# RMS-norm statistic of the two feed-forward blocks: sums of squares laid out as token rows, reciprocal root kept in `acc`, new row-wise spread

A Trainium2 kernel in raw Bass, reviewed for correctness before it was run.

## The reference

~~~python
import jax, jax.numpy as jnp
from jax import lax
import numpy as np
D_MODEL = 1024
BATCH = 1
SEQ = 512
DEPTH = 2
CHUNK = 64
D_FF = 2816
SSD_WIDTH = D_MODEL // 2
SSD_HEAD_DIM = 64
SSD_HEADS = SSD_WIDTH // SSD_HEAD_DIM
SSD_GROUPS = 2
SSD_STATE = 64
SSD_CONV = 4
SSD_CONV_DIM = SSD_WIDTH + 2 * SSD_GROUPS * SSD_STATE
HG_WIDTH = D_MODEL - SSD_WIDTH
HG_HEADS = 8
HG_VAL_HEAD = HG_WIDTH // HG_HEADS
HG_KEY_HEAD = 64
HG_KEY_DIM = HG_HEADS * HG_KEY_HEAD
HG_CHUNK = 16
D_MIX = SSD_WIDTH + HG_WIDTH
D_PROJ = SSD_WIDTH + SSD_CONV_DIM + SSD_HEADS + 2 * HG_KEY_DIM + 2 * HG_WIDTH
NORM_EPS = 1e-6
kernel_name = "hymba_ssd_hgrn2_macaron_trunk"
def rmsnorm(x, w):
    xf = x.astype(jnp.float32)
    xf = xf * lax.rsqrt(jnp.mean(xf * xf, axis=-1, keepdims=True) + NORM_EPS)
    return (xf * w.astype(jnp.float32)).astype(x.dtype)
def swiglu(h, w_gate, w_up, w_down):
    return (jax.nn.silu(h @ w_gate) * (h @ w_up)) @ w_down
def chunk_state_scan(decay, contrib):
    decay_t = jnp.moveaxis(decay, 1, 0)
    contrib_t = jnp.moveaxis(contrib, 1, 0)
    def step(state, inp):
        d, c = inp
        return d * state + c, state
    _, prev = lax.scan(step, jnp.zeros_like(contrib_t[0]), (decay_t, contrib_t))
    return jnp.moveaxis(prev, 0, 1)
def causal_depthwise_conv(u, w, b):
    L = u.shape[1]
    upad = jnp.pad(u, ((0, 0), (SSD_CONV - 1, 0), (0, 0)))
    out = sum(upad[:, k:k + L] * w[k] for k in range(SSD_CONV))
    return out + b
def ssd_mixer(z, xbc_raw, dt_raw, conv_w, conv_b, dt_bias, a_log, d_skip, norm_w):
    Bsz, L, _ = z.shape
    nc = L // CHUNK
    R = SSD_HEADS // SSD_GROUPS
    xbc = jax.nn.silu(causal_depthwise_conv(xbc_raw, conv_w, conv_b))
    xs, Bm, Cm = jnp.split(xbc, [SSD_WIDTH, SSD_WIDTH + SSD_GROUPS * SSD_STATE], axis=-1)
    dt = jax.nn.softplus(dt_raw + dt_bias)
    A = -jnp.exp(a_log).reshape(SSD_GROUPS, R)
    xs = xs.reshape(Bsz, nc, CHUNK, SSD_GROUPS, R, SSD_HEAD_DIM)
    Bm = Bm.reshape(Bsz, nc, CHUNK, SSD_GROUPS, SSD_STATE)
    Cm = Cm.reshape(Bsz, nc, CHUNK, SSD_GROUPS, SSD_STATE)
    dt = dt.reshape(Bsz, nc, CHUNK, SSD_GROUPS, R)
    x_dt = xs * dt[..., None]
    a_cum = jnp.cumsum(dt * A, axis=2)
    causal = jnp.tril(jnp.ones((CHUNK, CHUNK), dtype=bool))[None, None, :, :, None, None]
    seg = a_cum[:, :, :, None] - a_cum[:, :, None, :]
    decay_ts = jnp.where(causal, jnp.exp(jnp.where(causal, seg, 0.0)), 0.0)
    cb = jnp.einsum('bctgn,bcsgn->bctsg', Cm, Bm)
    y_intra = jnp.einsum('bctsg,bctsgr,bcsgrp->bctgrp', cb, decay_ts, x_dt)
    decay_end = jnp.exp(a_cum[:, :, -1:] - a_cum)
    contrib = jnp.einsum('bcsgn,bcsgr,bcsgrp->bcgrpn', Bm, decay_end, x_dt)
    chunk_decay = jnp.exp(a_cum[:, :, -1])[..., None, None]
    s_prev = chunk_state_scan(chunk_decay, contrib)
    y_inter = jnp.einsum('bctgn,bcgrpn,bctgr->bctgrp', Cm, s_prev, jnp.exp(a_cum))
    y = y_intra + y_inter + d_skip.reshape(SSD_GROUPS, R)[:, :, None] * xs
    y = y.reshape(Bsz, L, SSD_WIDTH) * jax.nn.silu(z)
    yg = y.reshape(Bsz, L, SSD_GROUPS, SSD_WIDTH // SSD_GROUPS)
    yg = yg * lax.rsqrt(jnp.mean(yg * yg, axis=-1, keepdims=True) + NORM_EPS)
    return yg.reshape(Bsz, L, SSD_WIDTH) * norm_w
def hgrn2_mixer(q_raw, f_raw, i_raw, g_raw, lb, norm_w):
    Bsz, L, _ = q_raw.shape
    nc = L // HG_CHUNK
    kshp = (Bsz, nc, HG_CHUNK, HG_HEADS, HG_KEY_HEAD)
    lbh = lb.reshape(HG_HEADS, HG_KEY_HEAD)
    a = f_raw.reshape(kshp)
    q = jax.nn.silu(q_raw).reshape(kshp)
    f = lbh + (1.0 - lbh) * jax.nn.sigmoid(a)
    logf = jnp.log(f)
    k = (1.0 - lbh) * jax.nn.sigmoid(-a)
    v = i_raw.reshape(Bsz, nc, HG_CHUNK, HG_HEADS, HG_VAL_HEAD)
    b = jnp.cumsum(logf, axis=2)
    b_last = b[:, :, -1:]
    b_ref = b[:, :, HG_CHUNK // 2 - 1:HG_CHUNK // 2]
    qe_rel = q * jnp.exp(b - b_ref)
    ke_rel = k * jnp.exp(b_ref - b)
    kd = k * jnp.exp(b_last - b)
    mask = jnp.tril(jnp.ones((HG_CHUNK, HG_CHUNK), dtype=bool))
    scores = jnp.einsum('bcthd,bcshd->bchts', qe_rel, ke_rel)
    scores = jnp.where(mask, scores, 0.0)
    o_intra = jnp.einsum('bchts,bcshv->bcthv', scores, v)
    contrib = jnp.einsum('bcshd,bcshv->bchdv', kd, v)
    decay = jnp.exp(b_last[:, :, 0])[..., None]
    s_prev = chunk_state_scan(decay, contrib)
    o_inter = jnp.einsum('bcthd,bchdv->bcthv', q * jnp.exp(b), s_prev)
    o = (o_intra + o_inter).reshape(Bsz, L, HG_HEADS, HG_VAL_HEAD)
    o = o * lax.rsqrt(jnp.mean(o * o, axis=-1, keepdims=True) + NORM_EPS) * norm_w
    o = o * jax.nn.silu(g_raw.reshape(Bsz, L, HG_HEADS, HG_VAL_HEAD))
    return o.reshape(Bsz, L, HG_WIDTH)
def setup_inputs(seed: int = 0) -> dict:
    key = jax.random.key(seed)
    ks = jax.random.split(key, 24)
    f32 = jnp.float32
    def nrm(k, shape, fan_in):
        return jax.random.normal(k, shape, f32) * (fan_in ** -0.5)
    def gain(k, shape):
        return 1.0 + 0.05 * jax.random.normal(k, shape, f32)
    u = jax.random.uniform(ks[11], (DEPTH, SSD_HEADS), f32)
    dt0 = jnp.exp(u * (jnp.log(0.1) - jnp.log(0.001)) + jnp.log(0.001))
    dt_bias = dt0 + jnp.log(-jnp.expm1(-dt0))
    return {
        "x": jax.random.normal(ks[0], (BATCH, SEQ, D_MODEL), f32),
        "ffn1_norm": gain(ks[1], (DEPTH, D_MODEL)),
        "ffn1_w_gate": nrm(ks[2], (DEPTH, D_MODEL, D_FF), D_MODEL),
        "ffn1_w_up": nrm(ks[3], (DEPTH, D_MODEL, D_FF), D_MODEL),
        "ffn1_w_down": nrm(ks[4], (DEPTH, D_FF, D_MODEL), D_FF),
        "mix_norm": gain(ks[5], (DEPTH, D_MODEL)),
        "w_in": nrm(ks[6], (DEPTH, D_MODEL, D_PROJ), D_MODEL),
        "ssd_conv_w": nrm(ks[7], (DEPTH, SSD_CONV, SSD_CONV_DIM), SSD_CONV),
        "ssd_conv_b": 0.02 * jax.random.normal(ks[8], (DEPTH, SSD_CONV_DIM), f32),
        "ssd_dt_bias": dt_bias,
        "ssd_a_log": jnp.log(jax.random.uniform(ks[9], (DEPTH, SSD_HEADS), f32, 1.0, 16.0)),
        "ssd_d": gain(ks[10], (DEPTH, SSD_HEADS)),
        "ssd_norm_w": gain(ks[12], (DEPTH, SSD_WIDTH)),
        "hg_lb_logits": 0.5 * jax.random.normal(ks[13], (DEPTH, HG_KEY_DIM), f32),
        "hg_norm_w": gain(ks[14], (DEPTH, HG_VAL_HEAD)),
        "w_out": nrm(ks[15], (DEPTH, D_MIX, D_MODEL), D_MIX),
        "ffn2_norm": gain(ks[16], (DEPTH, D_MODEL)),
        "ffn2_w_gate": nrm(ks[17], (DEPTH, D_MODEL, D_FF), D_MODEL),
        "ffn2_w_up": nrm(ks[18], (DEPTH, D_MODEL, D_FF), D_MODEL),
        "ffn2_w_down": nrm(ks[19], (DEPTH, D_FF, D_MODEL), D_FF),
        "final_norm": gain(ks[20], (D_MODEL,)),
    }
def reference(x, ffn1_norm, ffn1_w_gate, ffn1_w_up, ffn1_w_down, mix_norm, w_in,
              ssd_conv_w, ssd_conv_b, ssd_dt_bias, ssd_a_log, ssd_d, ssd_norm_w,
              hg_lb_logits, hg_norm_w, w_out, ffn2_norm, ffn2_w_gate, ffn2_w_up,
              ffn2_w_down, final_norm):
    f32 = jnp.float32
    lb_p = jax.nn.softmax(hg_lb_logits.astype(f32), axis=0)
    lower_bounds = jnp.cumsum(lb_p, axis=0) - lb_p[0]
    split_idx = list(np.cumsum([SSD_WIDTH, SSD_CONV_DIM, SSD_HEADS,
                                HG_KEY_DIM, HG_KEY_DIM, HG_WIDTH])[:])
    for l in range(DEPTH):
        x = x + 0.5 * swiglu(rmsnorm(x, ffn1_norm[l]), ffn1_w_gate[l], ffn1_w_up[l], ffn1_w_down[l])
        h = rmsnorm(x, mix_norm[l])
        proj = (h @ w_in[l]).astype(f32)
        z, xbc, dt_raw, q_raw, f_raw, i_raw, g_raw = jnp.split(proj, split_idx, axis=-1)
        y_ssd = ssd_mixer(z, xbc, dt_raw, ssd_conv_w[l].astype(f32), ssd_conv_b[l].astype(f32),
                          ssd_dt_bias[l].astype(f32), ssd_a_log[l].astype(f32),
                          ssd_d[l].astype(f32), ssd_norm_w[l].astype(f32))
        y_hg = hgrn2_mixer(q_raw, f_raw, i_raw, g_raw, lower_bounds[l], hg_norm_w[l].astype(f32))
        y = jnp.concatenate([y_ssd, y_hg], axis=-1).astype(x.dtype)
        x = x + y @ w_out[l]
        x = x + 0.5 * swiglu(rmsnorm(x, ffn2_norm[l]), ffn2_w_gate[l], ffn2_w_up[l], ffn2_w_down[l])
    return rmsnorm(x, final_norm)
_drawn_inputs = setup_inputs
def setup_inputs(seed=0):
    import zlib
    import numpy as np
    out = dict(_drawn_inputs(seed))
    spreads = {}
    factors = {'ssd_conv_b': 2.851}
    for name, (base, spread) in spreads.items():
        noise = np.random.default_rng([zlib.crc32(name.encode()), seed]).standard_normal(out[name].shape)
        drawn = base * np.exp(spread * noise) if base else spread * noise
        out[name] = __import__('jax').numpy.asarray(drawn.astype(out[name].dtype))
    for name, factor in factors.items():
        out[name] = (out[name] * factor).astype(out[name].dtype)
    return out
~~~

## The kernel before

This version passed the check below.

Parts that the change does not touch are left out, as marked.

~~~python
import numpy as np
import concourse.bass as bass
from concourse import mybir
from concourse.alu_op_type import AluOpType as ALU
from contextlib import ExitStack
F32 = mybir.dt.float32
F32R = mybir.dt.float32r
I32 = mybir.dt.int32
ACT = mybir.ActivationFunctionType
AX = mybir.AxisListType
P = 128
DEPTH = 2
T = 512
TC = T // P
D = 1024
KD = D // P
FF = 2816
NJ = FF // P
SSD_W = 512
GN = 128
NP = 4
HALF = 64
CH = 16
CT = P // CH
CREF = CH // 2 - 1
EPS = 1e-6
BIG = 8e37
MAGIC = float(0x5F3759DF - 2 ** 22 - 2 ** 30)
NS = 4
BW = KD * P
UP_BLOCKS = 2 * NJ
DN_PIECES = [(0, 8), (8, 15), (15, 22)]
DN_BLOCKS = KD * len(DN_PIECES)
PROJ = ([("f", 0), ("f", 1), ("f", 2), ("f", 3), ("q", 0)]
# ... lines 35 to 37 left out
NPROJ = len(PROJ)
AT = {kp: n for n, kp in enumerate(PROJ)}
TURNS = [None, AT["B", 0], AT["C", 0], AT["g", 0]]
SCORES = [AT["q", 1], AT["q", 2], AT["q", 3], AT["xs", 0]]
OUTS = [AT["B", 0], AT["C", 0], AT["g", 0], AT["z", 0]]
VALUES_AFTER = 4
VALUES = 4
PBLOCKS = []
# ... lines 46 to 53 left out
MIX_ROWS = NPROJ + VALUES
# ... lines 55 to 57 left out
W = FFN2 + UP_BLOCKS + DN_BLOCKS
assert W % NS == 0 and MIX0 % NS == 0 and FFN2 % NS == 0
LAST_BLOCK = {n: MIX0 + i for i, (n, _, _) in enumerate(PBLOCKS)}
VALUES0 = MIX0 + PBLOCKS.index((-1, 0, 2))
assert VALUES0 + VALUES - 1 == LAST_BLOCK[-1]
WN = 0
CW = WN + 3 * KD
CB = CW + 6 * 4
SN = CB + 6
DC = SN + NP
HN = DC + NP
DTB = HN + 1
NEGA = DTB + 8
NIN = NEGA + 8
LB = NIN
OLB = LB + NP
NCOL = OLB + NP
CONV_B, CONV_C = 4, 5
LW = BW // 2
OUT_PIECES = [(half, c) for half in range(2) for c in range(TC)]
OUT_BANKS = (0, 1, 2, 3, 4, 5, 7, 6)
OUT_FRONT, OUT_BACK = (1, 2, 5, 7), (3, 4, 6, 8)
TANHS = ([("q", 0), ("q", 1), ("cv", "B"), ("q", 2), ("cv", "C"), ("q", 3), ("g", 0)]
         + [x for p in range(NP) for x in (("cv", p), ("z", p))] + [("g", 1), ("g", 2), ("g", 3)])
DVE_STEPS = 163
CONVS = ["B", "C", 0, 1, 2, 3]
# ... lines 84 to 88 left out
class Steps:
    def __init__(self, eng, sem):
        self.eng, self.sem, self.base, self.n = eng, sem, 0, 0
    def did(self, ins):
        ins.then_inc(self.sem, 1)
        self.n += 1
    def settle(self):
        self.eng.wait_ge(self.sem, self.base + self.n)
def trunk_kernel(nc, x_cols, cols, first_norm, logits, lead, up1, dn1, mix, dt_in, up2, dn2, out):
    ctx = ExitStack()
    with ctx:
        def sb(name, shape, dt=F32, at=ctx):
            return at.enter_context(nc.sbuf_tensor(name, shape, dt))
        def ev(name, per=0, before=0, credit=0):
            return Event(ctx.enter_context(nc.semaphore(name)), per, before, credit)
# ... lines 104 to 118 left out
        ROW = 4 * T
# ... lines 120 to 126 left out
        REGION = S0 + 62 * 1024
# ... lines 128 to 204 left out
        ps = ctx.enter_context(nc.psum_tensor("ps", [P, 8, T], F32))
# ... lines 206 to 211 left out
        DOWN, NORM = 4, 6
        MIXED = (4, 5, 1, 2, 4, 5, 7, 6)
# ... lines 214 to 246 left out
        dve_step = ctx.enter_context(nc.semaphore("dve_step"))
# ... lines 248 to 373 left out
        def _(pool):
            def made(ins, n):
                ins.then_inc(consts.sem, 1)
                pool.wait_ge(consts.sem, n)
            made(pool.memset(ident[:], 0.0), 1)
# ... lines 379 to 408 left out
        def _(act):
# ... lines 410 to 413 left out
            def squares(l, k):
                act.wait_ge(x_sum.sem, x_sum.upto(l, k - 1))
                act.activation(sq[:], x[:, k % KD, :], ACT.Square).then_inc(x_sq.sem, 1)
            def residual(l, k, gain, sum_first=False):
# ... lines 418 to 442 left out
            with act.Fori(0, DEPTH) as l:
# ... lines 444 to 659 left out
                ffn(1, FFN2, 2 * KD, WN + 2 * KD)
            act.wait_ge(norm_sum.sem, norm_sum.upto(DEPTH, 0))
            act.activation(rt[:], bank(NORM)[:, 0:TC], ACT.Ln, scale=1.0 / D, bias=first[:, 0:1])\
               .then_inc(last_log.sem, 1)
            act.wait_ge(last_log.sem, 1)
            act.activation(rt[:], rt[:], ACT.Exp, scale=-0.5).then_inc(last_exp.sem, 1)
            act.wait_ge(norm_rms.sem, norm_rms.upto(DEPTH, 0))
            for c in range(TC):
                act.wait_ge(out_turned.sem, OUT_FRONT[c])
                act.activation(stage[:, c, 0:T], bank(OUT_BANKS[c]), ACT.Copy,
                               scale=rt[:, c:c + 1]).then_inc(out_act.sem, 1)
        @block.vector
        def _(dve):
            own = Steps(dve, dve_step)
            did, settle = own.did, own.settle
            tt, ts, stt = dve.tensor_tensor, dve.tensor_scalar, dve.scalar_tensor_tensor
            def rsqrt(e, rms, bk, at, n, scale):
                src, minus_half, tmp = (bank(bk)[:, at + i * n:at + i * n + n] for i in range(3))
                did(ts(minus_half, src, -0.5 * scale, -0.5 * EPS, ALU.mult, ALU.add))
                settle()
                did(ts(rms[:].bitcast(I32), minus_half.bitcast(I32), -0.5, MAGIC, ALU.mult, ALU.add))
                for step in range(3):
                    settle()
                    did(tt(tmp, minus_half, rms[:], ALU.mult))
                    settle()
                    did(tt(tmp, tmp, rms[:], ALU.mult))
                    settle()
                    ins = stt(rms[:], tmp, 1.5, rms[:], ALU.add, ALU.mult)
                    if step < 2:
                        did(ins)
                    else:
                        ins.then_inc(e.sem, 1)
            def residual(l, k, gain, update, sum_first=False):
                update(k % KD).then_inc(x_tile.sem, 1)
                if sum_first:
                    sum_of_squares(l, k)
                low_part(l, k, gain)
                if not sum_first:
                    sum_of_squares(l, k)
            def low_part(l, k, gain):
                m = k % KD
                dve.wait_ge(x_high.sem, x_high.upto(l, k))
                stt(hlo[:, m, :], x[:, m, :], gain, hhi[:, m, :].bitcast(F32), ALU.mult, ALU.subtract)\
                    .then_inc(x_low.sem, 1)
            def sum_of_squares(l, k):
                m = k % KD
                dve.wait_ge(x_sq.sem, x_sq.upto(l, k))
                if m == 0:
                    dve.tensor_copy(acc[:], sq[:]).then_inc(x_sum.sem, 1)
                else:
                    dve.wait_ge(x_sum.sem, x_sum.upto(l, k - 1))
                    tt(acc[:], acc[:], sq[:], ALU.add).then_inc(x_sum.sem, 1)
            def norm(l, ph):
                dve.wait_ge(norm_sum.sem, norm_sum.upto(l, ph))
                rsqrt(norm_rms, rt, NORM, 0, TC, 1.0 / D)
            def norm_copy(l, ph):
                dve.wait_ge(norm_spread.sem, norm_spread.upto(l, ph))
                did(dve.tensor_copy(r[:], bank(NORM)))
            for e, n in ((g_out, 2), (u_out, 2), (proj_out, 3), (x_tile, 2), (tanh_used, 2)):
                for _ in range(n):
                    dve.sem_inc(e.sem, 1)
            dve.wait_ge(consts.sem, 10)
            did(tt(pick2[:], ident[0:40, 0:8], ident[0:40, 32:40], ALU.add))
            did(tt(sel[:], ident[:, 0:8], ident[:, 32:40], ALU.add))
            for i in (64, 96):
                settle()
                did(tt(sel[:], sel[:], ident[:, i:i + 8], ALU.add))
            def lead_low(m):
                q, part = m % NS, slice(m // NS * LW, m // NS * LW + LW)
                dve.wait_ge(high.sem if m >= NS else lead_high.sem, q + 1)
                tt(wlo[:, q, part], raw[:, q, part], whi[:, q, part].bitcast(F32), ALU.subtract)\
                    .then_inc(lead_split.sem, 1)
            def first_sum(m):
                dve.wait_ge(x_sq.sem, m + 1)
                if m == 1:
                    tt(acc[:], sq8[:, 0, :], sq8[:, 1, :], ALU.add).then_inc(x_sum.sem, 1)
                elif m:
                    dve.wait_ge(x_sum.sem, m)
                    tt(acc[:], acc[:], sq8[:, m, :], ALU.add).then_inc(x_sum.sem, 1)
            dve.sem_inc(x_sum.sem, 1)
            for m in range(KD):
                low_part(0, m - KD, first[:, m:m + 1])
                lead_low(m)
                if m == 1:
                    dve.wait_ge(loaded.sem, 32)
                    did(tt(lt[:, 0, :], lg[:, 0, :], lg[:, 1, :], ALU.max))
                    settle()
                    tt(lg[:], lg[:], lt[:, 0:1, :].to_broadcast([P, DEPTH, NP]), ALU.subtract)\
                        .then_inc(lg_max.sem, 1)
                if m >= NS:
# ... lines 750 to 752 left out
            with dve.Fori(0, DEPTH) as l:
# ... lines 754 to 759 left out
                def ready(e, k=0):
                    dve.wait_ge(e.sem, e.upto(l, k))
                def made(e, ins):
                    ins.then_inc(e.sem, 1)
                def alone():
                    settle()
                    did(dve.memset(spare[:], 0.0))
                def col(c):
                    return par[:, c:c + 1]
                def gate_bounds():
                    did(ts(par[:, CW:SN], par[:, CW:SN], 0.5, None, ALU.mult))
                    did(ts(par[:, NEGA:NEGA + 8], par[:, NEGA:NEGA + 8], -1.0, None, ALU.mult))
                    did(tt(lt[:, 0, :], lg[:, 0, :], lg[:, 1, :], ALU.add))
                    settle()
                    did(dve.reciprocal(lt[:, 1, :], lt[:, 0, :]))
                    settle()
                    did(tt(lp[:], lg[:], lt[:, 1:2, :].to_broadcast([P, DEPTH, NP]), ALU.mult))
                    settle()
                    did(tt(lt[:, 2, :], lp[:, 0, :], lp[:, 1, :], ALU.add))
                    did(tt(par_all[:, 0, LB:LB + NP], lp[:, 0, :], lp[:, 0, :], ALU.subtract))
                    settle()
                    did(tt(par_all[:, 1, LB:LB + NP], lt[:, 2, :], lp[:, 0, :], ALU.subtract))
                    settle()
                    did(dve.tensor_copy(par[:, LB:LB + NP], par_all[:, l, LB:LB + NP]))
                    did(ts(par[:, OLB:OLB + NP], par_all[:, l, LB:LB + NP], -1.0, 1.0, ALU.mult, ALU.add))
                def ffn(c, wb, k0, gain0):
                    norm(l, 2 * c)
                    norm_copy(l, 2 * c)
                    alone()
                    with dve.Fori(0, NJ // 2) as i:
                        for jj in range(2):
                            k = NJ * c + jj
                            dve.wait_ge(blk.sem, blk.upto(l, wb + 2 * jj) + NS * i)
                            made(g_out, tt(g2[:, jj, :], bank(jj), r[:], ALU.mult))
                            dve.wait_ge(blk.sem, blk.upto(l, wb + 2 * jj + 1) + NS * i)
                            made(u_out, tt(u2[:, jj, :], bank(2 + jj), r[:], ALU.mult))
                            dve.wait_ge(u_out.sem, u_out.upto(l, k) + 2 * i)
                            dve.wait_ge(silu_g.sem, silu_g.upto(l, k) + 2 * i)
                            made(hid, tt(u2[:, jj, :], g2[:, jj, :], u2[:, jj, :], ALU.mult))
                            dve.wait_ge(hid_high.sem, hid_high.upto(l, k) + 2 * i)
                            made(hid_low, tt(alo[:, 2 * i + jj, :], u2[:, jj, :],
                                             ahi[:, 2 * i + jj, :].bitcast(F32), ALU.subtract))
                    if c == 0:
                        gate_bounds()
                    else:
                        did(dve.memset(first[:, 0:1], EPS))
                        settle()
                        for m in range(KD):
                            ins = ts(gain_diag(m), ident[:], col(gain0 + m), None, ALU.mult)
                            if m < KD - 1:
                                did(ins)
                            else:
                                made(diag, ins)
                    for m in range(KD):
                        def down(m):
                            ready(blk, wb + UP_BLOCKS + 3 * m + 2)
                            return stt(x[:, m, :], bank(DOWN + m % 2), 0.5, x[:, m, :], ALU.mult, ALU.add)
                        residual(l, k0 + m, col(gain0 + m), down, c == 1 and m == KD - 1)
                ffn(0, 0, 0, WN)
# ... lines 819 to 821 left out
                dve.wait_ge(dtw_in.sem, dtw_in.upto(l, 15))
                made(dt_w, tt(wg[:, :, 0:8], dtw[:], par[:, WN:WN + KD].unsqueeze(2).to_broadcast([P, KD, 8]),
                              ALU.mult))
                norm(l, 1)
                def evac(n):
                    kind, p = PROJ[n]
# ... lines 828 to 833 left out
                    else:
                        before = [t for t in TANHS[:TANHS.index((kind, p))] if t[0] != "cv"]
                        if before:
                            ready(tanh_used, TANHS.index(before[-1]))
                        made(proj_out, stt(g2[:, 0, :], src, 0.5, r[:], ALU.mult, ALU.mult))
                def silu(kind, half, dst, e=None):
                    i = TANHS.index(kind)
                    ready(tanh, i)
                    made(tanh_used, stt(dst, th[:, i % 2, :], 1.0, half, ALU.add, ALU.mult))
                def gate_bound(p):
                    ready(f_exp, p)
                    made(f_gate, ts(km[:, p, :], km[:, p, :], BIG, None, ALU.min))
                def log_gate(p):
                    ready(f_log, p)
                    did(tt(b[:, p, :], b[:, p, :], vt[:, p, :], ALU.subtract))
                    settle()
                    made(f_sum, dve.tensor_tensor_scan(b[:, p, :], keep16[:], b[:, p, :], 0.0,
                                                       ALU.mult, ALU.add))
                def gate_key(p):
                    ready(f_inv, p)
                    did(tt(km[:, p, :], km[:, p, :], inv[p][:], ALU.mult))
                def each_tile(ap):
                    return ap.unsqueeze(1).to_broadcast([P, TC, 8])
                def in_heads(a):
                    return bank(3)[:, a * TC * 8:(a + 1) * TC * 8].rearrange("p (c h) -> p c h", c=TC)
                def dt_first():
                    ready(dt_tokens)
                    did(tt(dts[:, 0], in_heads(0), rt[:].unsqueeze(2).to_broadcast([P, TC, 8]), ALU.mult))
                    settle()
                    did(tt(dts[:, 0], dts[:, 0], each_tile(par[:, DTB:DTB + 8]), ALU.add))
                    settle()
                    made(dt_abs, stt(wend[:], dts[:, 0], -1.0, dts[:, 0], ALU.mult, ALU.min))
                def dt_rest():
                    ready(dt_log)
# ... lines 868 to 957 left out
                def hg_mask(p):
                    if p >= 2:
                        ready(o_done, p - 2)
                    for h in range(2):
                        ready(score, 2 * p + h)
                        alone()
                        made(score_masked, dve.copy_predicated(
                            in_tiles(sm[:, p % 2, h, :]),
                            causal[:].bitcast(I32).unsqueeze(1).to_broadcast([P, TC, P]),
                            in_tiles(bank(5 + h))))
                def hg_states(p):
                    ready(contrib, p)
                    did(dve.tensor_copy(hs[:, 0, :], bank(3)[:, 0:HALF]))
                    for c in range(1, TC - 1):
                        settle()
                        ins = stt(hs[:, c, :], hs[:, c - 1, :], dtile[:, TC * p + c:TC * p + c + 1],
                                  bank(3)[:, HALF * c:HALF * c + HALF], ALU.mult, ALU.add)
                        if c < TC - 2:
                            did(ins)
                        else:
                            made(state, ins)
                def cb_mask():
                    for g in range(2):
                        ready(cb, g)
                        made(cb_masked, tt(cbm[:, g], in_tiles(bank(5 + g)),
                                           causal[:].unsqueeze(1).to_broadcast([P, TC, P]), ALU.mult))
                def by_head(ap, p):
                    return ap[:, :, 2 * p:2 * p + 2].unsqueeze(3).to_broadcast([P, TC, 2, HALF])
                def ends():
                    ready(last_sums)
# ... lines 988 to 1002 left out
                def ssd_main(p):
                    g = p // 2
                    gg = slice(HALF * g, HALF * g + HALF)
                    for h in range(2):
                        ready(sums_exp, 2 * p + h)
# ... lines 1008 to 1011 left out
                def ssd_states(p):
                    g = p // 2
                    gg = slice(HALF * g, HALF * g + HALF)
                    ready(s_contrib, p)
                    did(dve.tensor_copy(st[gg, 1, :], bank(6)[gg, 0:P]))
                    for c in range(2, TC):
                        for h in range(2):
                            hh = slice(HALF * h, HALF * h + HALF)
                            if h == 0:
                                settle()
                            ins = stt(st[gg, c, hh], st[gg, c - 1, hh], eh[gg, h, c * P - P + P - 1:c * P - P + P],
                                      bank(6)[gg, (c - 1) * P + HALF * h:(c - 1) * P + HALF * h + HALF],
                                      ALU.mult, ALU.add)
                            if c == TC - 1 and h == 1:
                                made(s_state, ins)
                            else:
                                did(ins)
                def ssd_gate(p):
                    ready(y_done, p)
                    if p == 3:
                        ready(ssd_low, 0)
                    did(stt(y2[:, p % 3, :], xs[:, p % 2, :], col(DC + p), bank(7), ALU.mult, ALU.add))
                    settle()
                    made(y_gated, tt(y2[:, p % 3, :], y2[:, p % 3, :], zs[:, p % 2, :], ALU.mult))
                def group_add(g):
                    ready(y_sq, 2 * g + 1)
                    made(y_added, tt(sqb[:], sqb[:], sq[:], ALU.add))
                def group_rsqrt(g):
                    ready(group_sum, g)
                    rsqrt(group_norm, rg, 6, GROUP0, TC, 1.0 / (SSD_W // 2))
                def ssd_norm(p):
                    ready(group_spread, p // 2)
                    made(ssd_y, stt(y2[:, p % 3, :], y2[:, p % 3, :], col(SN + p), bank(7), ALU.mult, ALU.mult))
                def ssd_lo(p):
                    ready(ssd_high, p)
                    made(ssd_low, tt(slo[:, p, :], y2[:, p % 3, :], shi[:, p, :].bitcast(F32), ALU.subtract))
                def head_parts():
                    by_head = rh[:].rearrange("p (c h) -> p c h", c=TC)
                    did(dve.memset(rhl[:].bitcast(F32).rearrange("p c m -> p (c m)"), 0.0))
                    did(dve.tensor_copy(hpick[:], pick2[:].bitcast(F32).unsqueeze(2).to_broadcast([40, 2 * NP, HALF])))
                    settle()
                    ready(head_norm)
                    did(dve.tensor_copy(rhl[:, :, 0:8], by_head))
                    settle()
                    made(head_split, tt(rhl[:, :, 32:40], by_head, rhl[:, :, 0:8].bitcast(F32), ALU.subtract))
                def hg_norm(p, bk):
                    ready(head_spread, p)
                    made(head_used, stt(b[:, p, :], b[:, p, :], col(HN), bank(bk), ALU.mult, ALU.mult))
                    ready(head_used, p)
                def hg_gate(p):
# ... lines 1062 to 1073 left out
                did(dve.memset(df[1][:, :, 0], 0.0))
                did(ts(first8[:], keep16[:, 0:2 * NP * TC * CT:2], -1.0, 1.0, ALU.mult, ALU.add))
                did(ts(first4[:], keep16[:, 0:4 * NP * TC * CT // 2:4], -1.0, 1.0, ALU.mult, ALU.add))
                norm_copy(l, 1)
                settle()
                for n, (kind, pr) in enumerate(PROJ):
# ... lines 1080 to 1141 left out
                            hg_norm(0, 3)
                            hg_gate(0)
                            hg_lo(0)
                        if pr == 3:
                            hg_norm(1, 3)
                    if kind == "z":
                        ready(proj_out, n)
                        if pr == 0:
                            end_weights()
                        if pr == 3:
                            group_rsqrt(0)
                        ssd_inputs(pr)
                        silu(("z", pr), g2[:, 0, :], zs[:, pr % 2, :])
                        if pr:
                            ssd_gate(pr - 1)
                        ssd_main(pr)
                        if pr == 0:
                            ready(head_sum)
                            rsqrt(head_norm, rh, 7, 0, TC * 8, 1.0 / HALF)
                            head_parts()
                    if n == AT["g", 1]:
                        ssd_states(3)
                        ready(proj_out, n)
                        silu(("g", 1), g2[:, 0, :], gs[:, 1, :])
                        hg_gate(1)
                        ssd_norm(0)
                        ssd_norm(1)
                        hg_norm(2, 3)
                        hg_norm(3, 4)
                        hg_lo(1)
                    if n == AT["g", 2]:
                        ready(proj_out, n)
                        silu(("g", 2), g2[:, 0, :], gs[:, 0, :])
                        ssd_lo(0)
                        ssd_lo(1)
                        ssd_gate(3)
                        hg_gate(2)
# ... lines 1179 to 1188 left out
                for m in range(KD):
                    def mixed(m):
                        ready(blk, OUT0 + m)
                        return stt(x[:, m, :], bank(MIXED[m]), 1.0, x[:, m, :], ALU.mult, ALU.add)
                    residual(l, KD + m, col(WN + KD + m), mixed)
                ffn(1, FFN2, 2 * KD, WN + 2 * KD)
                assert own.n == DVE_STEPS, own.n
            own.base, own.n = ahead + DEPTH * DVE_STEPS, 0
            dve.wait_ge(last_log.sem, 1)
            minus_half, tmp = (bank(NORM)[:, i * TC:i * TC + TC] for i in (1, 2))
            did(ts(minus_half, bank(NORM)[:, 0:TC], -0.5 / D, -0.5 * EPS, ALU.mult, ALU.add))
            dve.wait_ge(last_exp.sem, 1)
            settle()
            did(tt(tmp, minus_half, rt[:], ALU.mult))
            settle()
            did(tt(tmp, tmp, rt[:], ALU.mult))
            settle()
            stt(rt[:], tmp, 1.5, rt[:], ALU.add, ALU.mult).then_inc(norm_rms.sem, 1)
            dve.wait_ge(norm_rms.sem, norm_rms.upto(DEPTH, 0))
            for c in range(TC):
                dve.wait_ge(out_turned.sem, OUT_BACK[c])
                dve.tensor_scalar(stage[:, c, T:2 * T], bank(OUT_BANKS[TC + c]), rt[:, c:c + 1], None,
                                  ALU.mult).then_inc(out_dve.sem, 1)
        @block.tensor
        def _(pe):
            mm = pe.matmul
            pe.wait_ge(consts.sem, 10)
            def products(dst, q, piece, moving, start, stop):
                s = slice(piece * P, piece * P + P)
                mh, ml = moving
                mm(dst, whi[:, q, s], mh, start=start, stop=False)
                mm(dst, whi[:, q, s], ml, start=False, stop=False)
                return mm(dst, wlo[:, q, s], mh, start=False, stop=stop)
            def norm_products(l, ph):
                pe.wait_ge(x_sum.sem, x_sum.upto(l, KD * ph - 1))
                for c in range(TC):
                    last = mm(bank(NORM)[:, c:c + 1], acc[:, c * P:(c + 1) * P], ones[:, 0:1],
                              start=True, stop=True)
                last.then_inc(norm_sum.sem, 1)
            def spread(e, dst, rms):
                for c in range(TC):
                    last = mm(dst[:, c * P:(c + 1) * P], rms[:, c:c + 1].to_broadcast([P, P]), ident[:],
                              start=True, stop=True)
                last.then_inc(e.sem, 1)
            def norm_spreads(l, ph):
                pe.wait_ge(norm_rms.sem, norm_rms.upto(l, ph))
                spread(norm_spread, bank(NORM), rt)
            def h_tile(k):
                return hhi[:, k, :], hlo[:, k, :]
            with pe.Fori(0, DEPTH) as l:
                def ready(e, k=0):
                    pe.wait_ge(e.sem, e.upto(l, k))
                def norm_steps(ph, n, k):
                    if n == 0 and k in (0, KD - 1):
                        ready(x_low, KD * ph - KD + (KD - 2 if k == 0 else KD - 1))
                    if (n, k) == (0, 5):
                        norm_products(l, ph)
                    if (n, k) == (1, 3):
                        norm_spreads(l, ph)
                def ffn(c, wb):
                    ph = 2 * c
                    def begin(i, q):
                        jj, kind = q // 2, q % 2
                        free = (g_out, u_out)[kind]
                        pe.wait_ge(free.sem, free.upto(l, NJ * c + jj - 2) + 2 * i)
                        pe.wait_ge(split.sem, split.upto(l, wb + q) + NS * i)
                    def begin_lead(q):
                        jj, kind = q // 2, q % 2
                        free = (g_out, u_out)[kind]
                        pe.wait_ge(free.sem, free.upto(l, NJ * c + jj - 2))
                        pe.wait_ge(lead_split.sem, q + 1)
                        pe.wait_ge(split.sem, l * (W + q + 1) + 1)
                    def tile_products(q, k):
                        return products(bank(2 * (q % 2) + q // 2), q, k, h_tile(k), k == 0, k == KD - 1)
                    def up_staggered():
                        for step in range(KD + NS - 1):
                            for q in range(NS):
                                k = step - q
                                if k == 0:
                                    if c == 0:
                                        begin_lead(q)
                                    else:
                                        begin(0, q)
                                        if q in (1, 2):
                                            ready(x_tile, KD + MIXED.index(3 - q))
                                if c == 0 and k == KD // 2:
                                    ready(split, wb + q)
                                if q == 0 and k < KD:
                                    ready(x_low, KD * ph - KD + k)
                                if 0 <= k < KD:
                                    last = tile_products(q, k)
                                if k == KD - 1:
                                    last.then_inc(blk.sem, 1)
                            if step == KD - 2:
                                norm_products(l, ph)
                            if step == KD:
                                norm_spreads(l, ph)
                    def up(i):
                        for q in range(NS):
                            begin(i, q)
                            for k in range(KD):
                                last = tile_products(q, k)
                            last.then_inc(blk.sem, 1)
                    up_staggered()
                    written_out = 3 if c == 0 else 0
                    for i in range(1, 1 + written_out):
                        up(i)
                    with pe.Fori(1 + written_out, NJ // 2) as i:
                        up(i)
                    with pe.Fori(0, 2) as i:
                        for mm4 in range(4):
                            pe.wait_ge(x_tile.sem, x_tile.upto(l, KD * ph + mm4 - 2) + 4 * i)
                            for s, (j0, j1) in enumerate(DN_PIECES):
                                w = wb + UP_BLOCKS + 3 * mm4 + s
                                ready(hid_low, NJ * c + j1 - 1)
                                pe.wait_ge(split.sem, split.upto(l, w) + 12 * i)
                                for j in range(j0, j1):
                                    last = products(bank(DOWN + mm4 % 2), w % NS, j - j0,
# ... lines 1307 to 1311 left out
                def values(i, w):
                    q = w % NS
                    for c in range(TC):
                        for kk in range(2):
                            k = 2 * i + kk
                            rows = slice(kk * T, kk * T + T)
                            mm(bank(4 + c), hhi[:, k, cols_of(c)], whi[:, q, rows], start=k == 0, stop=False)
                            mm(bank(4 + c), hlo[:, k, cols_of(c)], whi[:, q, rows], start=False, stop=False)
                            last = mm(bank(4 + c), hhi[:, k, cols_of(c)], wlo[:, q, rows],
                                      start=False, stop=k == KD - 1)
                    last.then_inc(blk.sem, 1)
                def dt_products():
                    ready(dt_w)
                    for k in range(KD):
                        g = 32 * (k % 4)
                        last = mm(bank(7)[g:g + 32, :], wg[:, k, :], x[:, k, :], start=k < 4, stop=k >= 4)
                    last.then_inc(dt_raw.sem, 1)
                def dt_select():
                    ready(dt_copied)
                    for c in range(TC):
                        last = mm(bank(3)[:, c * 8:c * 8 + 8], dtq[:, cols_of(c)], sel[:], start=True, stop=True)
                    last.then_inc(dt_tokens.sem, 1)
                def dt_cumulate():
                    ready(dt_made)
                    mm(bank(3)[:, TC * 8:2 * TC * 8], causal[:], dts[:, 1].rearrange("p c h -> p (c h)"),
                       start=True, stop=True).then_inc(dt_sums.sem, 1)
                def chunk_ends():
                    ready(dt_tok)
                    mm(bank(3)[:, 2 * TC * 8:3 * TC * 8], ident[:, P - 1:P].to_broadcast([P, P]),
                       dts[:, 1].rearrange("p c h -> p (c h)"), start=True, stop=True).then_inc(last_sums.sem, 1)
                def sums_turn():
                    ready(to_end)
                    for c in range(TC):
                        last = mm(bank(3)[0:40, cols_of(c)], ahl[:, c, :].bitcast(F32), ident[:], start=True, stop=True)
                    last.then_inc(acb_turned.sem, 1)
                def b_turn():
                    ready(tanh_used, TANHS.index(("cv", "B")))
                    for c in range(TC):
                        last = pe.transpose(bank(4)[:, cols_of(c)], bf[:, cols_of(c)], ident[:])
                    last.then_inc(b_turned.sem, 1)
                def cb_products():
                    ready(tanh_used, TANHS.index(("cv", "C")))
                    ready(score_masked, 5)
                    for c in range(TC):
                        for g in range(2):
                            gg = slice(HALF * g, HALF * g + HALF)
                            last = mm(bank(5 + g)[:, cols_of(c)], bf[gg, cols_of(c)], cf[gg, cols_of(c)],
                                      start=True, stop=True)
                            if c == TC - 1:
                                last.then_inc(cb.sem, 1)
# ... lines 1362 to 1434 left out
                def ssd_turn(p):
# ... lines 1436 to 1450 left out
                    for h in range(2):
                        k = 2 * p + h
                        mm(bank(4 + h), pick2[:, k:k + 1].to_broadcast([40, P]), acbs[:],
                           start=True, stop=True).then_inc(sums.sem, 1)
                def ssd_contribs(p):
                    gg = slice(HALF * (p // 2), HALF * (p // 2) + HALF)
# ... lines 1457 to 1504 left out
                def head_spreads(p, bk):
# ... lines 1506 to 1509 left out
                    mm(bank(bk), hpick[:, 2 * p:2 * p + 2, :].rearrange("r h m -> r (h m)"), hrow[:],
                       start=True, stop=True).then_inc(head_spread.sem, 1)
                def group_sums(g):
                    ready(y_added, g)
# ... lines 1514 to 1587 left out
                SOON, LATE = (0, 1, 4, 5, 6), (7, 2, 3)
# ... lines 1589 to 1626 left out
            FRONT, BACK = range(KD // 2), range(KD // 2, KD)
            pe.wait_ge(diag.sem, diag.upto(DEPTH - 1, 0))
            pe.wait_ge(x_tile.sem, x_tile.upto(DEPTH - 1, 3 * KD - 2))
            for c in range(2):
                turn(c, FRONT).then_inc(out_turned.sem, 1)
# ... lines 1632 to 1637 left out
            turn(3, FRONT).then_inc(out_turned.sem, 1)
            pe.wait_ge(norm_rms.sem, norm_rms.upto(DEPTH, 0))
            turn(TC + 3, BACK).then_inc(out_turned.sem, 1)
def kernel(**inputs):
# ... lines 1642 to 1658 left out
    cols = np.concatenate([
# ... lines 1660 to 1663 left out
        np.tile(a["hg_norm_w"], (1, 2))[:, :, None],
# ... lines 1665 to 1685 left out
    aps = [nc.dram_tensor(f"in_{k}", v.shape, mybir.dt.from_np(v.dtype), kind="ExternalInput").ap()
           for k, v in arrays.items()]
    out = nc.dram_tensor("out_0", a["x"].shape, F32, kind="ExternalOutput").ap()
# ... lines 1689 to 1692 left out
~~~

## The change

For both feed-forward norms, the sum of squares is now computed with a constant ones operand as the stationary side and `acc` as the moving side. Token chunk c therefore lands as a row repeated over 32-partition group c of the `NORM` bank. The Newton reciprocal root runs on that [128, 128] block and leaves its result in `acc[:, 0:P]`, which is free once the sums are taken. A one-hot column of `ident` then picks row 32c and broadcasts it to all partitions, giving the same [128, 512] scale that `norm_copy` moves into `r`. `rsqrt` takes an access pattern instead of a tensor so that it can work on a slice; the mixer and final norms keep the column form in `rt`.

~~~diff
--- before.py
+++ after.py
@@ -676,16 +676,16 @@
             def rsqrt(e, rms, bk, at, n, scale):
                 src, minus_half, tmp = (bank(bk)[:, at + i * n:at + i * n + n] for i in range(3))
                 did(ts(minus_half, src, -0.5 * scale, -0.5 * EPS, ALU.mult, ALU.add))
                 settle()
-                did(ts(rms[:].bitcast(I32), minus_half.bitcast(I32), -0.5, MAGIC, ALU.mult, ALU.add))
+                did(ts(rms.bitcast(I32), minus_half.bitcast(I32), -0.5, MAGIC, ALU.mult, ALU.add))
                 for step in range(3):
                     settle()
-                    did(tt(tmp, minus_half, rms[:], ALU.mult))
-                    settle()
-                    did(tt(tmp, tmp, rms[:], ALU.mult))
-                    settle()
-                    ins = stt(rms[:], tmp, 1.5, rms[:], ALU.add, ALU.mult)
+                    did(tt(tmp, minus_half, rms, ALU.mult))
+                    settle()
+                    did(tt(tmp, tmp, rms, ALU.mult))
+                    settle()
+                    ins = stt(rms, tmp, 1.5, rms, ALU.add, ALU.mult)
                     if step < 2:
                         did(ins)
                     else:
                         ins.then_inc(e.sem, 1)
@@ -710,9 +710,9 @@
                     dve.wait_ge(x_sum.sem, x_sum.upto(l, k - 1))
                     tt(acc[:], acc[:], sq[:], ALU.add).then_inc(x_sum.sem, 1)
             def norm(l, ph):
                 dve.wait_ge(norm_sum.sem, norm_sum.upto(l, ph))
-                rsqrt(norm_rms, rt, NORM, 0, TC, 1.0 / D)
+                rsqrt(norm_rms, rt[:], NORM, 0, TC, 1.0 / D)
             def norm_copy(l, ph):
                 dve.wait_ge(norm_spread.sem, norm_spread.upto(l, ph))
                 did(dve.tensor_copy(r[:], bank(NORM)))
             for e, n in ((g_out, 2), (u_out, 2), (proj_out, 3), (x_tile, 2), (tanh_used, 2)):
@@ -782,9 +782,10 @@
                     settle()
                     did(dve.tensor_copy(par[:, LB:LB + NP], par_all[:, l, LB:LB + NP]))
                     did(ts(par[:, OLB:OLB + NP], par_all[:, l, LB:LB + NP], -1.0, 1.0, ALU.mult, ALU.add))
                 def ffn(c, wb, k0, gain0):
-                    norm(l, 2 * c)
+                    dve.wait_ge(norm_sum.sem, norm_sum.upto(l, 2 * c))
+                    rsqrt(norm_rms, acc[:, 0:P], NORM, 0, P, 1.0 / D)
                     norm_copy(l, 2 * c)
                     alone()
                     with dve.Fori(0, NJ // 2) as i:
                         for jj in range(2):
@@ -1037,9 +1038,9 @@
                     ready(y_sq, 2 * g + 1)
                     made(y_added, tt(sqb[:], sqb[:], sq[:], ALU.add))
                 def group_rsqrt(g):
                     ready(group_sum, g)
-                    rsqrt(group_norm, rg, 6, GROUP0, TC, 1.0 / (SSD_W // 2))
+                    rsqrt(group_norm, rg[:], 6, GROUP0, TC, 1.0 / (SSD_W // 2))
                 def ssd_norm(p):
                     ready(group_spread, p // 2)
                     made(ssd_y, stt(y2[:, p % 3, :], y2[:, p % 3, :], col(SN + p), bank(7), ALU.mult, ALU.mult))
                 def ssd_lo(p):
@@ -1156,9 +1157,9 @@
                             ssd_gate(pr - 1)
                         ssd_main(pr)
                         if pr == 0:
                             ready(head_sum)
-                            rsqrt(head_norm, rh, 7, 0, TC * 8, 1.0 / HALF)
+                            rsqrt(head_norm, rh[:], 7, 0, TC * 8, 1.0 / HALF)
                             head_parts()
                     if n == AT["g", 1]:
                         ssd_states(3)
                         ready(proj_out, n)
@@ -1218,8 +1219,20 @@
                 mh, ml = moving
                 mm(dst, whi[:, q, s], mh, start=start, stop=False)
                 mm(dst, whi[:, q, s], ml, start=False, stop=False)
                 return mm(dst, wlo[:, q, s], mh, start=False, stop=stop)
+            def norm_rows(l, ph):
+                pe.wait_ge(x_sum.sem, x_sum.upto(l, KD * ph - 1))
+                for c in range(TC):
+                    last = mm(bank(NORM)[32 * c:32 * c + 32, 0:P], ones[:, 0:1].to_broadcast([P, 32]),
+                              acc[:, c * P:(c + 1) * P], start=True, stop=True)
+                last.then_inc(norm_sum.sem, 1)
+            def norm_row_spreads(l, ph):
+                pe.wait_ge(norm_rms.sem, norm_rms.upto(l, ph))
+                for c in range(TC):
+                    last = mm(bank(NORM)[:, c * P:(c + 1) * P], ident[:, 32 * c:32 * c + 1].to_broadcast([P, P]),
+                              acc[:, 0:P], start=True, stop=True)
+                last.then_inc(norm_spread.sem, 1)
             def norm_products(l, ph):
                 pe.wait_ge(x_sum.sem, x_sum.upto(l, KD * ph - 1))
                 for c in range(TC):
                     last = mm(bank(NORM)[:, c:c + 1], acc[:, c * P:(c + 1) * P], ones[:, 0:1],
@@ -1279,11 +1292,11 @@
                                     last = tile_products(q, k)
                                 if k == KD - 1:
                                     last.then_inc(blk.sem, 1)
                             if step == KD - 2:
-                                norm_products(l, ph)
+                                norm_rows(l, ph)
                             if step == KD:
-                                norm_spreads(l, ph)
+                                norm_row_spreads(l, ph)
                     def up(i):
                         for q in range(NS):
                             begin(i, q)
                             for k in range(KD):
~~~

## The check

The check is the build for the chip, then a run in the instruction-level simulator with its race detector on. The run must end, and the outputs must be finite and agree with the reference within bounds. The ways it can end:

A. it passes
B. a data race: two accesses to the same memory (SBUF, PSUM or DRAM) that nothing orders, a PSUM bank conflict among them
C. a semaphore race: a wait that different increments can meet, or an increment or clear that is not ordered with a wait and can change what the wait sees
D. deadlock or hang: instructions wait on each other for ever, whether the build finds the cycle, the simulator stops, or the run times out
E. NaN or inf turns up in an output or on the way
F. wrong values: finite, but they differ from the reference by more than the check allows
G. a read of memory that was never written or still holds another tile's data, or an access out of bounds
H. the build refuses the kernel: no space, an operand or instruction that the hardware rules do not allow, or a check of the builder such as low-precision accumulation
I. the chip stops the program with an error

## The review, before the run

**`acc`, now also the result buffer (least trusted place).**
- Its sums are written on the vector engine and end with `x_sum`. `norm_rows` waits on `x_sum.upto(l, KD * ph - 1)`, the same value as `norm_products`.
- Four matmuls read all 512 columns, and only the last increments `norm_sum`. Matmuls finish in order, and `norm_products` already signalled this way.
- The vector engine waits on `norm_sum.upto(l, 2 * c)` before `rsqrt` first writes `acc[:, 0:P]`, so the sums are not overwritten early.
- `norm_row_spreads` reads `acc[:, 0:P]` after `norm_rms`, which the last Newton step increments.
- The next write of `acc` is `dve.tensor_copy(acc[:], sq[:])` in the closing residual. It follows `norm_copy`, which waits on `norm_spread`, so all four spread reads are done. That chain also orders the last `rsqrt` write before the copy.
- The remaining risk is an overlay of `acc` in the omitted allocations. It would have to be written between `norm_sum` and `norm_spread`. No visible code does that.

**`NORM` bank (6).**
- `norm_rows` writes partitions 32c to 32c+31, columns 0:128. Four chunks cover all 128 partitions, so `src` has no unwritten element.
- `minus_half` is 128:256 and `tmp` is 256:384, inside the 512 columns. Both are written before they are read.
- Each matmul has `start=True, stop=True`. The Trainium skill's "PSUM — Partial Sum Buffer" page says such a start clears bits only in the bank and the quadrants written, so the groups do not disturb each other. No matmul accumulates.
- The spread overwrites all 512 columns only after `norm_rms`, when the vector engine has finished with the bank.
- The bank's previous reader before `norm_rows(l, 2)` is the mixer residual with `MIXED[7] = 6`. Its `x_tile` leads through the square to the final `x_sum`, so it is ordered. For ph 0 the last reader is an earlier `norm_copy`, followed by `alone()`.

**Matmul legality.**
- Output at partitions 0, 32, 64 and 96 with 32 stationary columns and K=128 is the form `dt_products` already uses: `bank(7)[g:g + 32, :]`.
- A zero-step stationary is already used in `spread`. `ident[:, P - 1:P].to_broadcast([P, P])` is already used in `chunk_ends` against fp32 data.
- `acc` with `ones`, and `ident` with fp32 operands, are existing dtype pairings. Moving width 128 is within one bank.

**Indexing.**
- Row 32c, column j of the block is the sum for token 128c+j.
- The spread writes row 32c of `acc[:, 0:P]` into columns 128c to 128c+127, on every partition. That is the layout `norm_copy` expects.
- The other 127 contraction terms are zero times a finite root, so no NaN arises.

**Vector counts and hazards.**
- `rsqrt` has the same number of `did` calls, so `DVE_STEPS` 163 still holds.
- Each dependent step still has `settle()` before it. The two-input steps take one PSUM and one SBUF operand.
- All callers now pass access patterns: `rt[:]`, `rg[:]`, `rh[:]` and `acc[:, 0:P]`. Bitcasting a slice is already done with `hhi[:, m, :].bitcast(F32)`.

**Semaphores.** `norm_sum`, `norm_rms` and `norm_spread` still get one increment per norm, at the same program points. No wait moved, so neither the counts nor the wait graph changes.

**`rt`.** The feed-forward blocks no longer write it. Visible readers are the mixer, after `norm(l, 1)`, and the ending, after its own `Ln`/`Exp`. Neither depends on the feed-forward value. The final sum still uses `acc` untouched, since no `rsqrt` follows the last residual.

**Numerics.** The same fp32 sum, seed and three Newton steps are used, and the pick multiplies by exactly 1.0.

Chances: A 90, B 3, C 1, D 1, E 1, F 2, G 0.5, H 1.4, I 0.1.

Forecast: A

## The result

The version passed the check. It also gave the right result on a Trainium2 chip.

## An earlier try

An earlier version of this change failed with a data race:

~~~text
PsumBankConflict: PSUM bank conflict (core 0): PE WRITE(ps) and the earlier PE WRITE(ps) both use PSUM bank 6, partitions 0-31, and nothing orders them: the earlier instruction is PE instruction #92 and engine PE is only synchronized with PE instructions through #70. PSUM collision: two Tensor Engine matmuls from different row tiles (stationary operands at SBUF partitions 0 and 32, tiling mode 32x128) write the same PSUM bank quadrant (partitions 0-127 and 0-127) without ordering. The PE array runs different row tiles of one tiling mode concurrently; on trn2 this is NRT error 1004 (PSUM_COLLISION) at 4 or more fp32 columns per matmul and silently wrong sums at 1-2 columns. Order the two with a semaphore wait, or put them on different banks. (neuron-cc's scheduler fences such pairs, in a pass concourse does not run; Tile serializes the accesses to each PSUM bank.)
Prior Instruction I-4379 :  PE Matmult wait:S[norm_rms]>=R[PE_tmp_4376] out=[dt.float32@ps_set+3072:[[4096, 128], [1, 128]]] in=[dt.float32@acc_set:[[512, 1], [1, 128]], dt.float32@ones_set:[[1, 1], [0, 128]]] start_tensor_calc=True stop_tensor_calc=True tile_size=(32, 128) tile_position=(0, 0) 
[cut]
~~~

From that version to this one:

~~~diff
--- before.py
+++ after.py
@@ -1223,21 +1223,20 @@
             def norm_rows(l, ph):
                 pe.wait_ge(x_sum.sem, x_sum.upto(l, KD * ph - 1))
                 for c in range(TC):
                     last = mm(bank(NORM)[32 * c:32 * c + 32, 0:P], ones[:, 0:1].to_broadcast([P, 32]),
                               acc[:, c * P:(c + 1) * P], start=True, stop=True)
                 last.then_inc(norm_sum.sem, 1)
             def norm_row_spreads(l, ph):
                 pe.wait_ge(norm_rms.sem, norm_rms.upto(l, ph))
                 for c in range(TC):
-                    row = slice(32 * c, 32 * c + 1)
-                    last = mm(bank(NORM)[:, c * P:(c + 1) * P], ones[row, 0:1].to_broadcast([1, P]), acc[row, 0:P],
-                              start=True, stop=True)
+                    last = mm(bank(NORM)[:, c * P:(c + 1) * P], ident[:, 32 * c:32 * c + 1].to_broadcast([P, P]),
+                              acc[:, 0:P], start=True, stop=True)
                 last.then_inc(norm_spread.sem, 1)
             def norm_products(l, ph):
                 pe.wait_ge(x_sum.sem, x_sum.upto(l, KD * ph - 1))
                 for c in range(TC):
                     last = mm(bank(NORM)[:, c:c + 1], acc[:, c * P:(c + 1) * P], ones[:, 0:1],
                               start=True, stop=True)
                 last.then_inc(norm_sum.sem, 1)
             def spread(e, dst, rms):
                 for c in range(TC):
~~~

## Which parts matter

Each of these was run through the same check:

- the change without its part at lines 680 to 687 (from `did(ts(rms[:].bitcast(I32), minus_half.bitcast(I32), -0.5, MAGIC, ALU.`) of the kernel before: passed the check
- the change without its part at lines 786 to 786 (from `norm(l, 2 * c)`) of the kernel before: produced NaN or inf ("NonfiniteError: g2 has 3640 nonfinite elements, 5.55419921875%")
- the change without its part at lines 1222 to 1285 (from `def norm_products(l, ph):`) of the kernel before: read memory that it had not written, or went out of bounds ("RuntimeError: Attempt to read data for psum tensor ps (id: 1) accessed memory that's partially uninitialized")

## Why

**One row tile per spread.** This place decided the history of the change. The earlier try picked row 32c with `ones[row, 0:1].to_broadcast([1, P])` against `acc[row, 0:P]`, a contraction over one partition that starts at 0, 32, 64 or 96. Each start selects a different row tile of the array. All four matmuls wrote 128 partitions of bank 6. The detector reported "stationary operands at SBUF partitions 0 and 32, tiling mode 32x128", with nothing ordering the pair. The disjoint columns `c * P:(c + 1) * P` did not help, because the conflict is per bank and quadrant.

The version here contracts over all 128 partitions: `ident[:, 32 * c:32 * c + 1].to_broadcast([P, P])` against `acc[:, 0:P]`. Every spread matmul now uses the full height of the array. The same row is chosen by a one in the stationary operand instead of by a start partition.

**Column tiles in `norm_rows`.** These four matmuls do use different tiles, but they differ by column: K is 128 and the output is `bank(NORM)[32 * c:32 * c + 32, 0:P]`. The Trainium skill's page "PSUM — Partial Sum Buffer" says different column tiles may access one bank at once on disjoint partitions, while row tiles may not. Each matmul here owns one quadrant.

**Every row finite.** The one-hot pick multiplies 127 rows by zero, which is harmless only if those rows are finite. Thirty-two stationary columns for each of four chunks fill all 128 partitions, so `rsqrt` reads written PSUM and leaves a finite root in every row. One stationary column per chunk would have left 31 rows of each quadrant unwritten by these matmuls (not run).

A related run does exist. Without the tensor-engine part, `norm_products` fills four columns while `rsqrt` reads 128, and the simulator stopped on "partially uninitialized" PSUM.

**`acc` as result buffer.** The order is a chain: final `x_sum`, then `norm_rows`, `norm_sum`, `rsqrt` writing `acc[:, 0:P]`, `norm_rms`, `norm_row_spreads`, `norm_spread`, `norm_copy`. The next `dve.tensor_copy(acc[:], sq[:])` comes later on the vector engine. `last.then_inc(norm_sum.sem, 1)` covers all four readers because matmuls finish in order. Of the four, only the first matmul reads columns 0 to 127 of `acc`, so a `norm_sum` increment on it would not have endangered `acc`; it would have let `rsqrt` read rows of the `NORM` bank that the later matmuls had yet to write (not run).

**Both ends must agree.** With `norm(l, 2 * c)` left in `ffn`, the root goes to `rt`, yet the spread still reads `acc[:, 0:P]`, which then holds sums of squares. The semaphore counts still match, and that run reported neither a race nor a deadlock before it stopped on nonfinite elements in `g2`. That `r` was too large is inferred; the message does not say which step first made the nonfinite value.

**What did not matter.** The version without the edit inside `rsqrt` passed, so taking `rms[:]` of an access pattern is harmless. Those lines are tidying.

**Not settled.** No run shows the margin of the numerics. Nor does any show whether the row-tile version would have collided on a chip.

## On a chip

The version gave the right result on a Trainium2 chip, so the simulator's pass was borne out there. A simulator pass alone would leave open whether the detector's model of concurrent array tiles matches the chip; the skill's PSUM page does report error 1004 measured on trn2 for row tiles sharing a bank and quadrant. The row-tile version itself was not run on a chip.

## The review in hindsight

The forecast was right. What decided it was the step-by-step ordering of `acc` from `x_sum` to `norm_copy`, together with the observation that "Four chunks cover all 128 partitions". The runs with a part left out bear on the second point and on the agreement of writer and reader.

There is one real gap. Under the `NORM` bank the review's only reason why these matmuls do not interfere was about clearing bits: "the groups do not disturb each other". Under legality it treated the 32-partition outputs only as a permitted form. It never asked whether matmuls in different array tiles may write one bank at the same time, and the earlier try failed on exactly that. The lines that answer it were visible: full-height operands in `norm_row_spreads`, and one quadrant per matmul in `norm_rows`. The conclusion holds, but that suspicion was left open.

The check that all callers pass access patterns was sound: the version without the edit inside `rsqrt` passed, but no run left a caller passing a bare tensor.

## What to carry to other kernels

When a matmul operand is cut to a few partitions, work out its row tile from the start partition, and check that matmuls from different row tiles of one tiling mode do not write one PSUM bank and quadrant unordered; disjoint columns are not enough. A one-hot column over all 128 partitions picks a row without changing tile, provided every row holds finite data. When a statistic changes its layout, check producer, arithmetic and consumer together: semaphore counts can still match while one of them uses the old buffer or shape.
